# A change to a kernel

A Trainium2 kernel in Tile for eight cores. Each change is traced through the code before it is run; then its result is given, and at the end why.

## The reference

~~~python
import math
import jax, jax.numpy as jnp
from jax import lax
import numpy as np
D_MODEL = 1024
BATCH = 1
SEQ = 1024
DEPTH = 2
N_A_LAYERS = DEPTH // 2
N_B_LAYERS = DEPTH - N_A_LAYERS
CONV_WIDTH = 31
N_HEADS = 16
HEAD_DIM = D_MODEL // N_HEADS
D_FF = 4 * D_MODEL
D_PLE = 256
Q_BLOCK = 128
EPS = 1e-6
NEG_BIG = -1e30
kernel_name = "yoco_conformer_fox_hybrid"
def rmsnorm(x, g):
    xf = x.astype(jnp.float32)
    y = xf * lax.rsqrt(jnp.mean(xf * xf, axis=-1, keepdims=True) + EPS)
    return (y * g.astype(jnp.float32)).astype(x.dtype)
def layernorm(x, g, b):
    xf = x.astype(jnp.float32)
    mu = jnp.mean(xf, axis=-1, keepdims=True)
    xc = xf - mu
    var = jnp.mean(xc * xc, axis=-1, keepdims=True)
    y = xc * lax.rsqrt(var + EPS)
    return (y * g.astype(jnp.float32) + b.astype(jnp.float32)).astype(x.dtype)
def conformer_conv(hn, w_pw1, b_pw1, w_dw, b_dw, ln_g, ln_b, w_pw2, b_pw2):
    u = hn @ w_pw1 + b_pw1
    a, g = jnp.split(u, 2, axis=-1)
    u = a * jax.nn.sigmoid(g)
    kern = w_dw[:, None, :].astype(u.dtype)
    u = lax.conv_general_dilated(
        u, kern, window_strides=(1,), padding=((CONV_WIDTH - 1, 0),),
        dimension_numbers=("NWC", "WIO", "NWC"),
        feature_group_count=D_MODEL) + b_dw
    u = layernorm(u, ln_g, ln_b)
    u = jax.nn.silu(u)
    return u @ w_pw2 + b_pw2
def shared_kv(h, kv_norm, w_kvf, b_f):
    B, S, _ = h.shape
    u = rmsnorm(h, kv_norm) @ w_kvf
    k = u[..., :D_MODEL].reshape(B, S, N_HEADS, HEAD_DIM)
    v = u[..., D_MODEL:2 * D_MODEL].reshape(B, S, N_HEADS, HEAD_DIM)
    f_logit = (u[..., 2 * D_MODEL:] + b_f).astype(jnp.float32)
    log_f = jax.nn.log_sigmoid(f_logit)
    c = jnp.cumsum(log_f, axis=1)
    return k, v, jnp.transpose(c, (0, 2, 1))
def fox_attention(hn, w_q, w_o, k, v, c_bhs):
    B, S, _ = hn.shape
    nb = S // Q_BLOCK
    q = (hn @ w_q).reshape(B, S, N_HEADS, HEAD_DIM) * (HEAD_DIM ** -0.5)
    qb = jnp.transpose(q.reshape(B, nb, Q_BLOCK, N_HEADS, HEAD_DIM), (1, 0, 2, 3, 4))
    cb = jnp.transpose(c_bhs.reshape(B, N_HEADS, nb, Q_BLOCK), (2, 0, 1, 3))
    k_pos = jnp.arange(S)
    def one_block(args):
        q_blk, c_blk, i = args
        s = jnp.einsum("bqhd,bkhd->bhqk", q_blk, k,
                       preferred_element_type=jnp.float32)
        bias = c_blk[:, :, :, None] - c_bhs[:, :, None, :]
        q_pos = i * Q_BLOCK + jnp.arange(Q_BLOCK)
        causal = k_pos[None, :] <= q_pos[:, None]
        s = jnp.where(causal, s + bias, NEG_BIG)
        pr = jax.nn.softmax(s, axis=-1)
        return jnp.einsum("bhqk,bkhd->bqhd", pr.astype(v.dtype), v)
    o = lax.map(one_block, (qb, cb, jnp.arange(nb)))
    o = jnp.transpose(o, (1, 0, 2, 3, 4)).reshape(B, S, D_MODEL)
    return o @ w_o
def setup_float32(seed: int = 0) -> dict:
    key = jax.random.key(0)
    ks = jax.random.split(key, 32)
    f32 = jnp.float32
    nrm = lambda k, shape, scale: (jax.random.normal(k, shape, f32) * scale)
    gain = lambda k, shape: 1.0 + 0.05 * jax.random.normal(k, shape, f32)
    D = D_MODEL
    x = jax.random.normal(ks[0], (BATCH, SEQ, D), f32)
    p = jax.random.normal(ks[1], (DEPTH, BATCH, SEQ, D_PLE), f32)
    mix_norm = gain(ks[2], (DEPTH, D))
    conv_w_pw1 = nrm(ks[3], (N_A_LAYERS, D, 2 * D), D ** -0.5)
    conv_b_pw1 = nrm(ks[4], (N_A_LAYERS, 2 * D), 0.02)
    conv_w_dw = nrm(ks[5], (N_A_LAYERS, CONV_WIDTH, D), CONV_WIDTH ** -0.5)
    conv_b_dw = nrm(ks[6], (N_A_LAYERS, D), 0.02)
    conv_ln_g = gain(ks[7], (N_A_LAYERS, D))
    conv_ln_b = nrm(ks[8], (N_A_LAYERS, D), 0.02)
    conv_w_pw2 = nrm(ks[9], (N_A_LAYERS, D, D), 0.5 * D ** -0.5)
    conv_b_pw2 = nrm(ks[10], (N_A_LAYERS, D), 0.02)
    kv_norm = gain(ks[11], (D,))
    w_kvf = jnp.concatenate([
        nrm(ks[12], (D, 2 * D), D ** -0.5),
        nrm(ks[13], (D, N_HEADS), 0.1 * D ** -0.5),
    ], axis=1)
    b_f = jax.random.uniform(ks[14], (N_HEADS,), f32, 1.0, 6.0)
    attn_w_q = nrm(ks[15], (N_B_LAYERS, D, D), D ** -0.5)
    attn_w_o = nrm(ks[16], (N_B_LAYERS, D, D), 0.5 * D ** -0.5)
    ffn_norm = gain(ks[17], (DEPTH, D))
    ffn_w1 = nrm(ks[18], (DEPTH, D, D_FF), D ** -0.5)
    ffn_w2 = nrm(ks[19], (DEPTH, D_FF, D), 0.5 * D_FF ** -0.5)
    ple_norm = gain(ks[20], (DEPTH, D))
    ple_w_gate = nrm(ks[21], (DEPTH, D, D), D ** -0.5)
    ple_w_proj = nrm(ks[22], (DEPTH, D_PLE, D), 0.5 * D_PLE ** -0.5)
    final_norm = gain(ks[23], (D,))
    return {"x": x, "p": p, "mix_norm": mix_norm,
            "conv_w_pw1": conv_w_pw1, "conv_b_pw1": conv_b_pw1,
            "conv_w_dw": conv_w_dw, "conv_b_dw": conv_b_dw,
            "conv_ln_g": conv_ln_g, "conv_ln_b": conv_ln_b,
            "conv_w_pw2": conv_w_pw2, "conv_b_pw2": conv_b_pw2,
            "kv_norm": kv_norm, "w_kvf": w_kvf, "b_f": b_f,
            "attn_w_q": attn_w_q, "attn_w_o": attn_w_o,
            "ffn_norm": ffn_norm, "ffn_w1": ffn_w1, "ffn_w2": ffn_w2,
            "ple_norm": ple_norm, "ple_w_gate": ple_w_gate, "ple_w_proj": ple_w_proj,
            "final_norm": final_norm}
def reference_float32(x, p, mix_norm, conv_w_pw1, conv_b_pw1, conv_w_dw, conv_b_dw,
              conv_ln_g, conv_ln_b, conv_w_pw2, conv_b_pw2, kv_norm, w_kvf, b_f,
              attn_w_q, attn_w_o, ffn_norm, ffn_w1, ffn_w2, ple_norm, ple_w_gate,
              ple_w_proj, final_norm):
    h = x
    k = v = c_bhs = None
    for i in range(DEPTH):
        hn = rmsnorm(h, mix_norm[i])
        if i < N_A_LAYERS:
            h = h + conformer_conv(hn, conv_w_pw1[i], conv_b_pw1[i], conv_w_dw[i],
                                   conv_b_dw[i], conv_ln_g[i], conv_ln_b[i],
                                   conv_w_pw2[i], conv_b_pw2[i])
        else:
            j = i - N_A_LAYERS
            if j == 0:
                k, v, c_bhs = shared_kv(h, kv_norm, w_kvf, b_f)
            h = h + fox_attention(hn, attn_w_q[j], attn_w_o[j], k, v, c_bhs)
        hn = rmsnorm(h, ffn_norm[i])
        h = h + jnp.square(jax.nn.relu(hn @ ffn_w1[i])) @ ffn_w2[i]
        gate = jax.nn.sigmoid(rmsnorm(h, ple_norm[i]) @ ple_w_gate[i])
        h = h + gate * (p[i] @ ple_w_proj[i])
    return rmsnorm(h, final_norm)
_drawn_inputs = setup_float32
def setup_float32(seed=0):
    import zlib
    import numpy as np
    out = dict(_drawn_inputs(seed))
    spreads = {}
    factors = {'mix_norm': 3.218,
     'conv_b_pw1': 7.937,
     'conv_b_dw': 4.478,
     'conv_ln_g': 3.157,
     'conv_ln_b': 8.0,
     'conv_b_pw2': 2.761,
     'kv_norm': 6.634,
     'ple_norm': 8.0}
    for name, (base, spread) in spreads.items():
        noise = np.random.default_rng([zlib.crc32(name.encode()), seed]).standard_normal(out[name].shape)
        drawn = base * np.exp(spread * noise) if base else spread * noise
        out[name] = __import__('jax').numpy.asarray(drawn.astype(out[name].dtype))
    for name, factor in factors.items():
        out[name] = (out[name] * factor).astype(out[name].dtype)
    return out
def setup_inputs():
    return {k: jnp.asarray(v).astype(jnp.bfloat16) for k, v in setup_float32(0).items()}
def reference(**inputs):
    out = reference_float32(**{k: v.astype(jnp.float32) for k, v in inputs.items()})
    return jax.tree.map(lambda v: v.astype(jnp.bfloat16), out)
~~~

## The kernel

This version passes the check below. Parts that the changes do not touch are left out, as marked.

~~~python
import numpy as np
import ml_dtypes
import concourse.bass as bass
from concourse import mybir
from concourse.libnrt import PhysicalAddress, get_dma_mask_from_physical, logical_to_physical_core_id, TRN2_NUM_CORES_PER_NODE
dt = mybir.dt
BF = dt.bfloat16
FH = dt.float16
F32 = dt.float32
AF = mybir.ActivationFunctionType
ALU = mybir.AluOpType
AX = mybir.AxisListType
NODE = TRN2_NUM_CORES_PER_NODE
EPS = 1e-6
NEG = -1e30
R8 = ("core_a", "core_b", "hbm")
def input_shard_spec():
    return {
        "p": (None, None, R8, None),
        "ffn_w1": (None, None, "hbm"),
        "ffn_w2": (None, "hbm", None),
    }
def _mates(arm):
    first = arm.logical - arm.logical % 8
    return [logical_to_physical_core_id(first % NODE + r, arm.node_id_4, trn_type="TRN2") for r in range(8)]
def kernel(tc, ins, outs):
    nc = tc.nc
    out = outs[0]
    PE, V, A, P = nc.tensor, nc.vector, nc.scalar, nc.gpsimd
    bf = ml_dtypes.bfloat16
    eye = np.eye(128, dtype=np.float32)
    causal = np.where(np.arange(128)[None, :] <= np.arange(128)[:, None], 0.0, NEG).astype(np.float32)
    delta = np.tile(np.eye(32, dtype=np.float32), (4, 1))
    cst_np = np.concatenate([eye, causal, causal.T, delta], axis=1).astype(bf)
    cst_d = nc.inline_tensor(np.ascontiguousarray(cst_np), name="cst_bf")
    tri_np = 0.0625 * np.concatenate([np.triu(np.ones((128, 128), np.float32)), np.ones((128, 128), np.float32)], axis=1)
    tri_d = nc.inline_tensor(np.ascontiguousarray(tri_np.astype(np.float32)), name="cst_tri")
    NB = 9
    DEPTH = 3
    from contextlib import ExitStack
    with ExitStack() as es:
        sb = es.enter_context(tc.sbuf_pool(name="sb", bufs=1))
        wp = es.enter_context(tc.sbuf_pool(name="wp", bufs=NB))
        wk = es.enter_context(tc.sbuf_pool(name="wk", bufs=2))
        pools = {}
        def open_psum(name, bufs):
            pools["cm"] = tc.psum_pool(name=name, bufs=bufs, reuse_waits="tile")
            pools["p"] = pools["cm"].__enter__()
        def close_psum():
            pools["cm"].__exit__(None, None, None)
        open_psum("ps0", 8)
        es.enter_context(tc.manual_schedule())
        def bank(dtype=F32, tag="bank", bufs=None):
            kw = {} if bufs is None else {"bufs": bufs}
            return pools["p"].tile([128, 512 if dtype == F32 else 1024], dtype, name="bank", tag=tag, **kw)
        w3 = lambda ap: ap.rearrange("(k p) c -> p k c", p=128)
        chunks = []
        def add(key, shp, parts, gate=None):
            chunks.append((key, shp, parts, gate))
        def add_cols(key, ap, c0):
            v = w3(ap)[:, :, c0:c0 + 512]
            add(key, [128, 8, 512], [((slice(4 * i, 4 * i + 4), slice(None)), v[:, 4 * i:4 * i + 4, :]) for i in range(2)])
        def add_rows(key, ap, r0):
            v = ap[r0:r0 + 512, :].rearrange("(k p) c -> p k c", p=128)
            add(key, [128, 4, 1024], [((slice(2 * i, 2 * i + 2), slice(None)), v[:, 2 * i:2 * i + 2, :]) for i in range(2)])
        pw1 = w3(ins["conv_w_pw1"][0])
        for c in range(4):
            add(("pw1", c), [128, 8, 512], [((slice(None), slice(256 * i, 256 * i + 256)), pw1[:, :, 1024 * i + 256 * c:1024 * i + 256 * c + 256]) for i in range(2)])
        for c in range(2):
            add_cols(("p2", c), ins["conv_w_pw2"][0], 512 * c)
        def add_ffn(l):
            for c in range(4):
                add_cols(("w1", l, c), ins["ffn_w1"][l], 512 * c)
            v = ins["ple_w_proj"][l].rearrange("(k p) c -> p k c", p=128)
            add(("pj", l), [128, 2, 1024], [((slice(None), slice(None)), v)])
            for c in range(4):
                add_rows(("w2", l, c), ins["ffn_w2"][l], 512 * c)
            for c in range(2):
                add_cols(("wg", l, c), ins["ple_w_gate"][l], 512 * c)
        add_ffn(0)
        for nm in ("k", "q", "v"):
            for c in range(2):
                if nm == "q":
                    add_cols(("q", c), ins["attn_w_q"][0], 512 * c)
                else:
                    add_cols((nm, c), ins["w_kvf"], (0 if nm == "k" else 1024) + 512 * c)
        for c in range(2):
            add_cols(("wo", c), ins["attn_w_o"][0], 512 * c)
        add_ffn(1)
        order = [c[0] for c in chunks]
# ... lines 91 to 95 left out
        def dep(a, b):
            tc.add_manual_dep(a.ins, b.ins.name, mybir.DependencyInfo(mybir.DependencyClass.Sync, mybir.DependencyReason.DATA), reason="pace")
        def load_upto(n):
            while pos[0] < min(n, len(chunks)):
                key, shp, parts, _ = chunks[pos[0]]
                t = wp.tile(shp, BF, name="w", tag="w")
                for (ks, cs), src in parts:
                    d = nc.sync.dma_start(out=t[:, ks, cs], in_=src)
                    if len(issued) >= DEPTH:
                        dep(d, issued[-DEPTH])
# ... lines 106 to 112 left out
        LIMIT = [4]
        def W(key):
            load_upto(min(order.index(key) + NB, LIMIT[0]))
            return loaded[key]
        half = sb.tile([128, 1], F32, name="half")
        V.memset(half[:], -0.5)
        epst = sb.tile([128, 1], F32, name="epst")
        V.memset(epst[:], EPS)
        junk = sb.tile([128, 1024], BF, name="junk")
        def act_table(f):
            A.activation(junk[:, 0:1], half[:], f)
        act_table(AF.Sigmoid)
        wsrc = sb.tile([128, 512], BF, name="wsrc")
        V.memset(wsrc[:], 0.0)
        def warm(n):
            b = bank()
            for i in range(n):
                PE.matmul(b[:], lhsT=wsrc[:, 0:128], rhs=wsrc[:], start=True, stop=True)
        warm(3)
        x = sb.tile([128, 1024], BF, name="x")
        xh = sb.tile([32, 1024], BF, name="xh")
        pid = nc.sync.partition_id()
        nc.sync.dma_start(out=x[:], in_=ins["x"][0, bass.ds(pid * 128, 128), :])
        nc.sync.dma_start(out=xh[:], in_=ins["x"][0, bass.ds((pid + 7) % 8 * 128 + 96, 32), :])
        cst = sb.tile([128, 416], BF, name="cst")
        rows1 = sb.tile([32, 128], BF, name="rows1")
        rows2 = sb.tile([56, 128], BF, name="rows2")
        r2 = lambda ap: ap.rearrange("(a b) -> a b", b=128)
        r3 = lambda ap: ap.rearrange("l (a b) -> (l a) b", b=128)
        nc.sync.dma_start(out=cst[:], in_=cst_d[:])
        A.dma_start(out=rows1[0:16, :], in_=r3(ins["mix_norm"]))
        A.dma_start(out=rows1[16:32, :], in_=r2(ins["conv_b_pw1"][0]))
        wdw = sb.tile([31, 1024], BF, name="wdw")
        A.dma_start(out=wdw[:], in_=ins["conv_w_dw"][0])
        bdw = sb.tile([1, 1024], BF, name="bdw")
        bp2 = sb.tile([1, 1024], BF, name="bp2")
        ptok = sb.tile([128, 2, 256], BF, name="ptok")
        wf = sb.tile([128, 8, 16], BF, name="wf")
        bfb = sb.tile([128, 16], BF, name="bfb")
        tri = sb.tile([128, 256], F32, name="tri")
        fnb = sb.tile([128, 1024], BF, name="fnb")
        S_ = nc.sync.dma_start
        small += [
            lambda: None,
            lambda: S_(out=bdw[:], in_=ins["conv_b_dw"][0:1, :]),
            lambda: S_(out=rows2[0:8, :], in_=r2(ins["conv_ln_g"][0])),
            lambda: S_(out=rows2[8:16, :], in_=r2(ins["conv_ln_b"][0])),
            lambda: S_(out=rows2[24:40, :], in_=r3(ins["ffn_norm"])),
            lambda: S_(out=rows2[40:56, :], in_=r3(ins["ple_norm"])),
            lambda: (S_(out=rows2[16:24, :], in_=r2(ins["kv_norm"][:])), S_(out=bp2[:], in_=ins["conv_b_pw2"][0:1, :])),
            lambda: S_(out=ptok[:], in_=ins["p"][:, 0].rearrange("l t c -> t l c")),
            lambda: S_(out=wf[:], in_=w3(ins["w_kvf"])[:, :, 2048:2064]),
            lambda: S_(out=bfb[:], in_=ins["b_f"][:].partition_broadcast(128)),
            lambda: S_(out=tri[:], in_=tri_d[:]),
            lambda: S_(out=fnb[:], in_=ins["final_norm"][:].partition_broadcast(128)),
        ]
        ident = cst[:, 0:128]
        maskS = cst[:, 128:256]
        maskT = cst[:, 256:384]
        dl = cst[:, 384:416]
        identh = sb.tile([128, 128], FH, name="identh")
        onesf = tri[:, 128:256]
        load_upto(2)
        M = sb.tile([128, 32, 156], FH, name="M")
        V.memset(M[:, :, 155:156], 0.0)
        uT = sb.tile([128, 8, 160], FH, name="uT")
        kaug = [sb.tile([128, 1024], FH, name=f"kaug{i}") for i in range(2)]
        QA = sb.tile([128, 2, 1024], FH, name="QA")
        qaug = [QA[:, i, :] for i in range(2)]
        vaug = sb.tile([128, 8, 2, 65], FH, name="vaug")
        V.memset(vaug[:, :, :, 64:65], 1.0)
        X1 = sb.tile([128, 64 + 48], FH, name="X1")
        P.memset(X1[:], 0.0)
        X2 = sb.tile([128, 64 + 80], FH, name="X2")
        P.memset(X2[:], 16.0)
        onesr = sb.tile([1, 128], BF, name="onesr")
        P.memset(onesr[:], 1.0)
        fpad = sb.tile([128, 24], F32, name="fpad")
        V.memset(fpad[:, 0:8], 0.0)
        frecv = fpad[:, 8:24].rearrange("p (r n) -> p r n", n=2)
        fsc = [sb.tile([128, 24], F32, name=f"fsc{i}") for i in range(3)]
        for t in fsc:
            V.memset(t[:, 0:8], 0.0)
        orecv = sb.tile([128, 8, 128], FH, name="orecv")
        hTo = [sb.tile([128, 8, 128], FH, name=f"hTo{l}") for l in range(2)]
        prt = [sb.tile([128, 1024], BF, name=f"prt{l}") for l in range(2)]
        fin = sb.tile([128, 6, 1024], BF, name="fin")
        relay = sb.tile([128, 1024], BF, name="relay")
        h = sb.tile([128, 1024], FH, name="h")
        c1_ = sb.tile([128, 32], F32, name="c1_")
        c2_ = sb.tile([128, 56], F32, name="c2_")
# ... lines 204 to 207 left out
        def bcast(moves, recvs):
            s = sems.pop(0)
            tot = 0
            for (out_ap, in_ap, kw) in moves:
                tot += cc.remote_dma_broadcast_einops(out_ap, in_ap, remote_sem=s, **kw)
            return lambda: cc.wait_inc(s, tot, acquire=recvs)
        def pair(dst, src):
            s = sems.pop(0)
            for arm in tc.SwitchCoreId([mybir.EngineType.Pool], n=NODE):
                me = arm.logical % 8
                pa = PhysicalAddress.from_phys(_mates(arm)[me ^ 1])
                cc.remote_dma(dst, src, remote_sem=s, pid=pa.pnc, routing_id=pa.rid, dma_engine_mask=0xffff)
            return lambda: cc.wait_inc(s, 16, acquire=[dst])
        def p2p(me, ms_, to, dst, src, sem, n=None):
            m = get_dma_mask_from_physical(ms_[me], ms_[to])
            es_ = [e for e in range(16) if m >> e & 1][:n]
            pa = PhysicalAddress.from_phys(ms_[to])
            cc.remote_dma(dst, src, remote_sem=sem, pid=pa.pnc, routing_id=pa.rid, dma_engine_mask=sum(1 << e for e in es_))
        hmask = sb.tile([128, 1], F32, name="hmask")
        for arm in tc.SwitchCoreId([mybir.EngineType.Pool], n=NODE):
            P.memset(hmask[:], 0.0 if arm.logical % 8 == 0 else 1.0)
        def rstd_of(a, b, name):
            t = wk.tile([128, 1], F32, name="var", tag="var" + name)
            P.tensor_tensor(t[:], a, b, ALU.add)
            r = wk.tile([128, 1], F32, name="rstd", tag="rstd" + name)
            P.tensor_tensor(r[:], t[:], half[:], ALU.pow)
            return r
        def square(src, name, scale=1.0 / 32.0):
            ms = wk.tile([128, 1], F32, name="ms", tag="ms" + name)
            n = src.shape[-1]
            A.activation(junk[:, 0:n], src, AF.Square, scale=scale, accum_out=ms[:])
            return ms
        def mse(parts, eps, name):
            t = wk.tile([128, 1], F32, name="mse", tag="mse" + name)
            if len(parts) == 1:
                V.tensor_scalar(t[:], parts[0][:], eps, None, ALU.add)
            else:
                V.tensor_scalar(t[:], parts[0][:], parts[1][:], eps, ALU.add, ALU.add)
            return t
        def tblk(src, ks, dtype=FH):
            bs = []
            for par in range(2):
                b = bank(dtype)
                bs.append(b)
                for i, k in enumerate(ks[par::2]):
                    PE.transpose(b[:, 128 * i:128 * i + 128], src[:, 128 * k:128 * k + 128], identh[:] if dtype == FH else ident)
            return bs
        def evac(dst, src, g, on_act):
            if on_act:
                if g is None:
                    A.copy(dst, src)
                else:
                    A.activation(dst, src, AF.Copy, scale=g)
            else:
                if g is None:
                    V.tensor_copy(dst, src)
                else:
                    V.tensor_scalar(dst, src, g, None, ALU.mult)
        def tevac(bs, ks, pairs):
            for d, g in pairs:
                for i in range(len(ks) // 2):
                    for par in range(2):
                        k = ks[2 * i + par]
                        evac(d[:, k, :], bs[par][:, 128 * i:128 * i + 128], None if g is None else g[:, k:k + 1], par == 0)
        LO, HI, H4, H6 = range(0, 4), range(4, 8), range(4, 6), range(6, 8)
        tp = bank(BF)
        V.tensor_copy(identh[:], ident)
        PE.transpose(tp[:, 0:32], rows1[:], ident[0:32, 0:32])
        warm(4)
        ms = sb.tile([128, 2], F32, name="msx")
        V.memset(ms[:], 0.0)
        A.activation(junk[:], x[:], AF.Square, scale=1.0 / 32.0, accum_out=ms[:, 0:1])
        A.activation(junk[0:32, :], xh[:], AF.Square, scale=1.0 / 32.0, accum_out=ms[0:32, 1:2])
        half2 = sb.tile([128, 2], F32, name="half2")
        V.memset(half2[:], -0.5)
        rsx = sb.tile([128, 2], F32, name="rsx")
        P.tensor_scalar(ms[:], ms[:], EPS, None, ALU.add)
        P.tensor_tensor(rsx[:], ms[:], half2[:], ALU.pow)
        V.tensor_copy(c1_[:], tp[:, 0:32])
        mix = [c1_[:, 0:8], c1_[:, 8:16]]
        bpw1 = c1_[:, 16:32]
        xn = wk.tile([128, 1024], FH, name="hn", tag="hn", bufs=1)
        xnh = sb.tile([32, 1024], FH, name="xnh")
        xT = sb.tile([128, 8, 160], FH, name="xT")
        V.tensor_scalar(xn[:, 0:512], x[:, 0:512], rsx[:, 0:1], None, ALU.mult)
        V.tensor_scalar(xnh[:], xh[:], rsx[0:32, 1:2], None, ALU.mult)
        V.tensor_scalar(xn[:, 512:1024], x[:, 512:1024], rsx[:, 0:1], None, ALU.mult)
        wps = bank(BF)
        for k in range(8):
            PE.transpose(wps[:, 32 * k:32 * k + 31], wdw[:, 128 * k:128 * k + 128], ident[0:31, 0:31])
        for ks in (LO, HI):
            bs = [bank(FH), bank(FH)]
            for k in ks:
                o = 160 * (k % 4 // 2)
                PE.transpose(bs[k % 2][:, o:o + 32], xnh[:, 128 * k:128 * k + 128], identh[0:32, 0:32])
                PE.transpose(bs[k % 2][:, o + 32:o + 160], xn[:, 128 * k:128 * k + 128], identh[:])
            for k in ks:
                o = 160 * (k % 4 // 2)
                evac(xT[:, k, :], bs[k % 2][:, o:o + 160], mix[0][:, k:k + 1], k % 2 == 0)
        wT0 = sb.tile([128, 8, 32], BF, name="wT0")
        P.memset(wT0[:], 0.0)
        dlf = sb.tile([128, 32], F32, name="dlf")
        P.tensor_copy(dlf[:], dl)
        V.tensor_copy(wT0[:, :, 0:31], wps[:, 0:256].rearrange("p (k t) -> p k t", k=8)[:, :, 0:31])
        wT = sb.tile([128, 8, 4, 8], BF, name="wT")
        for j in range(4):
            for q in range(4):
                (V if q else P).tensor_copy(wT[32 * j:32 * j + 32, :, q, :], wT0[32 * q:32 * q + 32].rearrange("p k (m j) -> p k m j", j=4)[:, :, :, j])
        Sd = [wp.tile([128, 32, 128], BF, name="w", tag="w") for _ in range(2)]
        Sv = lambda q, m: Sd[q // 16][:, :, 8 * (q % 16) + m]
        wTf = wT[:].rearrange("p k q m -> p (k q m)")
        def stationary(qu):
            for c in range(32):
                o = Sd[qu // 2][:, c, 64 * (qu % 2):64 * (qu % 2) + 64]
                a = wTf[:, 64 * qu:64 * qu + 64]
                if c % 4 < 3:
                    V.tensor_scalar(o, a, dlf[:, c:c + 1], None, ALU.mult)
                else:
                    A.activation(o, a, AF.Copy, scale=dlf[:, c:c + 1])
        def expand(b0, b1, engines):
            V.tensor_scalar(uT[:, b0:b1, 0:32], uT[:, b0:b1, 0:32], hmask[:], None, ALU.mult)
            for i, (q, j) in enumerate((q, j) for q in range(4) for j in range(4)):
                n = 156 if j < 3 else 155
                o = M[32 * j:32 * j + 32, 4 * b0 + q:4 * b1:4, 0:n]
                a = uT[32 * q:32 * q + 32, b0:b1, j + 2:j + 2 + n]
                e = engines[i % len(engines)]
                (A.copy if e is A else e.tensor_copy)(o, a)
        cvb = []
        st6 = sb.tile([128, 4, 6], F32, name="st6")
        def conv(c):
            b = bank()
            cvb.append(b[:, 0:256])
            PE.matmul(b[:, 0:256], lhsT=onesr[:], rhs=bdw[:, 256 * c:256 * c + 256], start=True, stop=False, skip_group_check=True)
            for q in range(8 * c, 8 * c + 8):
                o = 32 * (q - 8 * c)
                for m in range(8):
                    PE.matmul(b[:, o:o + 32], lhsT=M[:, q, 4 * m:4 * m + 128], rhs=Sv(q, m), start=False, stop=(m == 7), skip_group_check=True)
            V.bn_stats(st6[:, c, :], b[:, 0:256])
        stationary(0)
        for c in range(4):
            w = W(("pw1", c))
            bs = [bank(), bank()]
            for o in (0, 1, 2, 3):
                for k in range(8):
                    PE.matmul(bs[o % 2][:, 160 * (o // 2):160 * (o // 2) + 160], lhsT=w[:, k, 128 * o:128 * o + 128], rhs=xT[:, k, :], start=(k == 0), stop=(k == 7))
            for u in range(2):
                j = 2 * c + u
                sg = wk.tile([128, 160], FH, name="sg", tag="sg")
                A.activation(sg[:], bs[u][:, 160:320], AF.Sigmoid, bias=bpw1[:, 8 + j:9 + j])
                V.scalar_tensor_tensor(uT[:, j, :], bs[u][:, 0:160], bpw1[:, j:j + 1], sg[:], ALU.add, ALU.mult)
                if c == 3:
                    expand(j, j + 1, [V, A, V, P])
            if c < 3:
                expand(2 * c, 2 * c + 2, [V, A, V, P, V])
                stationary(c + 1)
            if c > 0:
                conv(c - 1)
        conv(3)
        act_table(AF.Silu)
        LIMIT[0] = order.index(("wo", 0))
        W(("p2", 0))
        tp = bank(BF)
        PE.transpose(tp[:, 0:56], rows2[:], ident[0:56, 0:56])
        V.tensor_copy(c2_[:], tp[:, 0:56])
        gc = lambda r0: c2_[:, r0:r0 + 8]
        lng, lnb, kvn = gc(0), gc(8), gc(16)
        ffnn = [gc(24), gc(32)]
        plen = [gc(40), gc(48)]
        warm(8)
        mv = sb.tile([128, 2], F32, name="mv")
        V.bn_aggr(mv[:], st6[:])
        rs = rstd_of(mv[:, 1:2], epst[:], "ln")
        nmr = sb.tile([128, 1], F32, name="nmr")
        V.scalar_tensor_tensor(nmr[:], mv[:, 0:1], -1.0, rs[:], ALU.mult, ALU.mult)
        z = wk.tile([128, 1024], FH, name="hn", tag="hn", bufs=1)
        for i in range(4):
            o = z[:, 256 * i:256 * i + 256]
            if i % 2 == 0:
                V.tensor_scalar(o, cvb[i], mv[:, 0:1], rs[:], ALU.subtract, ALU.mult)
            else:
                A.activation(o, cvb[i], AF.Identity, scale=rs[:], bias=nmr[:])
        yT = wk.tile([128, 8, 128], FH, name="hT", tag="hT")
        for ks in (LO, HI):
            b = bank(FH)
            for i, k in enumerate(ks):
                PE.transpose(b[:, 128 * i:128 * i + 128], z[:, 128 * k:128 * k + 128], identh[:])
            for i, k in enumerate(ks):
                A.activation(yT[:, k, :], b[:, 128 * i:128 * i + 128], AF.Silu, scale=lng[:, k:k + 1], bias=lnb[:, k:k + 1])
        halves = [slice(0, 512), slice(512, 1024)]
        def mm_tok(c0, c1, lhs, wsf, mid=None, at=None, bias=None):
            b = bank()
            n, o, w = c0 // 512, c0 % 512, c1 - c0
            ws = wsf(n)
            if bias is not None:
                PE.matmul(b[:, 0:w], lhsT=onesr[:], rhs=bias[:, c0:c1], start=True, stop=False)
            for i, (l_, w_) in enumerate(zip(lhs, ws)):
                if mid is not None and i == at:
                    mid()
                PE.matmul(b[:, 0:w], lhsT=l_, rhs=w_[:, o:o + w], start=(i == 0 and bias is None), stop=(i == len(lhs) - 1))
            return b
        def linear_h(lhs, wsf, upd, gs, bias=None):
            hT = wk.tile([128, 8, 128], FH, name="hT", tag="hT")
            nk = len(lhs)
            piece = lambda ks: lambda: tevac(tblk(h, ks), ks, [(hT, gs)])
            upd(slice(0, 512), mm_tok(0, 512, lhs, wsf, bias=bias))
            upd(slice(512, 768), mm_tok(512, 768, lhs, wsf, piece(LO), nk - 1, bias=bias))
            upd(slice(768, 1024), mm_tok(768, 1024, lhs, wsf, piece(H4), nk - 2 if nk == 8 else nk - 4, bias=bias))
            piece(H6)()
            return hT
        def upd_add(res):
            def f(sl, b):
                for o in range(0, sl.stop - sl.start, 256):
                    c = slice(sl.start + o, sl.start + o + 256)
                    V.tensor_tensor(h[:, c], b[:, o:o + 256], res[:, c], ALU.add)
            return f
        hT = linear_h([yT[:, k, :] for k in range(8)], lambda n: [W(("p2", n))[:, k, :] for k in range(8)], upd_add(x), ffnn[0], bias=bp2)
        ppr = sb.tile([128, 2, 1024], FH, name="ppr")
        def proj_t(l):
            b = bank(BF)
            pT = wk.tile([128, 2, 128], BF, name="pT", tag="pT", bufs=1)
            for k in range(2):
                PE.transpose(b[:, 128 * k:128 * k + 128], ptok[:, l, 128 * k:128 * (k + 1)], ident)
            V.tensor_copy(pT[:].rearrange("p k t -> p (k t)"), b[:, 0:256])
            return pT
        def proj(l, pT):
            for n in range(2):
                b = bank()
                for k in range(2):
                    PE.matmul(b[:], lhsT=pT[:, k, :], rhs=W(("pj", l))[:, k, halves[n]], start=(k == 0), stop=(k == 1))
                V.tensor_scalar(ppr[:, l, halves[n]], b[:], 0.5, None, ALU.mult)
        def ffn(l, hT, gs2):
            arrive = pair(hTo[l][:], hT[:])
            ms = [square(h[:, halves[n]], f"f{n}") for n in range(2)]
            t = mse(ms, EPS, "f")
            r2_ = wk.tile([128, 1], F32, name="r2", tag="r2")
            if l == 0:
# ... lines 444 to 449 left out
            hid = [wk.tile([128, 16, 128], BF, name=f"hid{i}", tag=f"hid{i}", bufs=1) for i in range(2)]
            for who in range(2):
                src = hT if who == 0 else hTo[l]
                if who == 1:
                    pT = proj_t(l)
                    arrive()
                for c in range(4):
                    w = W(("w1", l, c))
                    b = bank()
                    if who == 0 and c == 0:
                        for kr in (LO, H4, H6):
                            for f in range(4):
                                for k in kr:
                                    PE.matmul(b[:, 128 * f:128 * f + 128], lhsT=w[:, k, 128 * f:128 * f + 128], rhs=src[:, k, :], start=(k == 0 and f == 0), stop=(k == 7 and f == 3), skip_group_check=True)
                    else:
                        for f in range(4):
                            for k in range(8):
                                PE.matmul(b[:, 128 * f:128 * f + 128], lhsT=w[:, k, 128 * f:128 * f + 128], rhs=src[:, k, :], start=(k == 0), stop=(k == 7))
                    rl = wk.tile([128, 512], F32, name="rl", tag="rl")
                    A.activation(rl[:], b[:], AF.Relu)
                    V.tensor_tensor(hid[who][:, 4 * c:4 * c + 4, :].rearrange("p f t -> p (f t)"), rl[:], b[:], ALU.mult)
            proj(l, pT)
            w2 = lambda n: [W(("w2", l, f // 4))[:, f % 4, halves[n]] for f in range(16)]
            psend = wk.tile([128, 1024], BF, name="psend", tag="psend", bufs=1)
            for n in range(2):
# ... lines 475 to 477 left out
            hp = wk.tile([128, 1024], F32, name="hp", tag="hp", bufs=1)
            first = [True]
            def upd(sl, b):
                if first[0]:
                    first[0] = False
                    arrive()
                    for q in range(2):
                        V.scalar_tensor_tensor(hp[:, halves[q]], prt[l][:, halves[q]], r2_[:], h[:, halves[q]], ALU.mult, ALU.add)
                for o in range(0, sl.stop - sl.start, 256):
                    c = slice(sl.start + o, sl.start + o + 256)
                    V.scalar_tensor_tensor(h[:, c], b[:, o:o + 256], r2_[:], hp[:, c], ALU.mult, ALU.add)
            gT = linear_h([hid[0][:, f, :] for f in range(16)], w2, upd, plen[l])
            ms = [square(h[:, halves[n]], f"g{n}", scale=1.0 / 16.0) for n in range(2)]
            V.tensor_scalar(ms[0][:], ms[0][:], 4 * EPS, None, ALU.add)
            rs = rstd_of(ms[1][:], ms[0][:], "g")
            hbase = wk.tile([128, 1024], FH, name="hn", tag="hn", bufs=1)
            for n in range(2):
                V.tensor_tensor(hbase[:, halves[n]], h[:, halves[n]], ppr[:, l, halves[n]], ALU.add)
            wg = lambda n: [W(("wg", l, n))[:, k, :] for k in range(8)]
            lhs = [gT[:, k, :] for k in range(8)]
            late = []
            for (c0, c1) in ((0, 512), (512, 768), (768, 1024)):
                b = mm_tok(c0, c1, lhs, wg)
                cs = [slice(c, c + 256) for c in range(c0, c1, 256)]
                sgs = []
                for q, sl in enumerate(cs):
                    sg = wk.tile([128, 256], FH, name="gsg", tag=f"gsg{q}")
                    A.activation(sg[:], b[:, 256 * q:256 * q + 256], AF.Tanh, scale=rs[:])
                    sgs.append(sg)
                for f in late:
                    f()
                for q, sl in enumerate(cs):
                    gp = wk.tile([128, 256], FH, name="gp", tag="gp")
                    V.tensor_tensor(gp[:], sgs[q][:], ppr[:, l, sl], ALU.mult)
                    V.tensor_tensor(h[:, sl], hbase[:, sl], gp[:], ALU.add)
                late = [lambda sl=sl: gs2(sl, sl.start // 256) for sl in cs]
            for f in late:
                f()
        msq = []
        ffn(0, hT, lambda sl, q: msq.append(square(h[:, sl], f"q{q}")))
        hk = sb.tile([128, 8, 128], FH, name="hk")
        hq = sb.tile([128, 8, 128], FH, name="hq")
        mq = sb.tile([128, 8], F32, name="mq")
        P.tensor_scalar(mq[:], mix[1], 0.125, None, ALU.mult)
        bl = []
        for ks in (LO, H4, H6):
            bl.append((tblk(h, ks), ks))
            tevac(*bl[-1], [(hk, kvn)])
            if ks != H6:
                warm(5)
        V.tensor_scalar(msq[0][:], msq[0][:], msq[1][:], EPS, ALU.add, ALU.add)
        V.tensor_tensor(msq[0][:], msq[0][:], msq[2][:], ALU.add)
        rs = rstd_of(msq[3][:], msq[0][:], "k")
        dgf = sb.tile([128, 128], F32, name="dgf")
        V.tensor_scalar(dgf[:], ident, rs[:], 16.0, ALU.mult, ALU.mult)
        b = bank()
        for k in range(8):
            PE.matmul(b[:, 0:16], lhsT=hk[:, k, :], rhs=wf[:, k, :], start=(k == 0), stop=(k == 7))
        bk = []
        for c in range(2):
            w = W(("k", c))
            b2 = bank()
            bk.append(b2)
            for j in range(4):
                for k in range(8):
                    PE.matmul(b2[:, 128 * j:128 * j + 128], lhsT=w[:, k, 128 * j:128 * j + 128], rhs=hk[:, k, :], start=(k == 0), stop=(k == 7))
                if c == 1 and j == 1:
                    brb = bank()
                    PE.matmul(brb[:, 0:128], lhsT=onesf, rhs=dgf[:], start=True, stop=True)
        for bb, ks in bl:
            tevac(bb, ks, [(hq, mq)])
        rbc = sb.tile([128, 128], F32, name="rbc")
        V.tensor_copy(rbc[:], brb[:, 0:128])
        fl = sb.tile([128, 16], F32, name="fl")
        V.scalar_tensor_tensor(fl[:], b[:, 0:16], rs[:], bfb[:], ALU.mult, ALU.add)
        fs = sb.tile([128, 16], F32, name="fs")
# ... lines 554 to 556 left out
        def feat_out(nm, banks, dst):
            snd = sb.tile([128, 8, 128], FH, name="snd" + nm)
            for c in range(2):
                V.tensor_tensor(snd[:, 4 * c:4 * c + 4, :], banks[c][:].rearrange("p (a t) -> p a t", a=4), rbc[:].unsqueeze(1).to_broadcast([128, 4, 128]), ALU.mult)
            return bcast([(dst[hd][0:64, :].rearrange("p (r t) -> p r t", r=8), snd[64 * hd:64 * hd + 64], dict(rearrange="R p S t -> S p R t")) for hd in range(2)], [dst[0][0:64, :], dst[1][0:64, :]])
# ... lines 562 to 580 left out
        c1 = sb.tile([128, 16], F32, name="c1")
        c2 = sb.tile([128, 16], F32, name="c2")
# ... lines 583 to 587 left out
        vs = sb.tile([128, 8, 128], FH, name="vs")
        def vproj(c, b, k0, k1):
            w = W(("v", c))
            for k in range(k0, k1):
                PE.matmul(b[:], lhsT=hk[:, k, :], rhs=w[:, k, :], start=(k == 0), stop=(k == 7))
            if k1 == 8:
                A.activation(vs[:, 4 * c:4 * c + 4, :].rearrange("p a t -> p (a t)"), b[:], AF.Copy, scale=rs[:])
# ... lines 595 to 607 left out
        osend = wk.tile([128, 8, 128], FH, name="sd", tag="sd", bufs=1)
        X2v = X2[:, 64:144].rearrange("p (a b) -> p a b", b=5)
        QB = list(range(7, -1, -1))
        nms = {}
        def smm(b, o, qb, hd, c0, n):
            last = c0 + n == 128 * (qb + 1)
            PE.matmul(b[:, o:o + n], lhsT=qaug[hd][:, 128 * qb:128 * qb + 128], rhs=kaug[hd][:, c0:c0 + n], start=True, stop=not last)
            if last:
                PE.matmul(b[:, o + n - 128:o + n], lhsT=ident, rhs=maskS, start=False, stop=True)
        def spass(n, hd):
            qb = QB[n]
            L = 128 * (qb + 1)
            if n not in nms:
                nms[n] = wk.tile([128, 2, 2], F32, name="nm", tag="nm", bufs=3)
# ... lines 622 to 635 left out
            mx = wk.tile([128, 2], F32, name="mx", tag="mx")
# ... lines 637 to 643 left out
        def mrow(n):
            b = bank(tag="m", bufs=1)
            for e in range(2):
                i = 2 * n + e
                PE.matmul(b[0:69, 128 * e:128 * e + 128], lhsT=X2[:, 5 * i:5 * i + 69], rhs=identh[:], start=True, stop=True)
            qb = QB[n]
            A.copy(QA[64:69, :, 128 * qb:128 * qb + 128], b[64:69, 0:256].rearrange("p (e t) -> p e t", e=2))
        pts = {}
        def tmm(b, o, qb, hd, kb):
            PE.matmul(b[:, o:o + 128], lhsT=kaug[hd][:, 128 * kb:128 * kb + 128], rhs=qaug[hd][:, 128 * qb:128 * qb + 128], start=True, stop=kb != qb)
            if kb == qb:
                PE.matmul(b[:, o:o + 128], lhsT=ident, rhs=maskT, start=False, stop=True)
        def tpass(n, hd):
            qb = QB[n]
            nk = qb + 1
            if n not in pts:
                pts[n] = wk.tile([128, 2, 8, 128], FH, name="pt", tag="pt")
# ... lines 661 to 674 left out
        def pvpass(n):
            qb = QB[n]
            b = bank(tag="o", bufs=1)
            for e in range(2):
                for kb in range(qb + 1):
                    PE.matmul(b[:, 65 * e:65 * e + 65], lhsT=pts[n][:, e, kb, :], rhs=vaug[:, kb, e, :], start=(kb == 0), stop=(kb == qb))
            bv_ = b[:, 0:130].rearrange("p (e d) -> p e d", e=2)
            rc = wk.tile([128, 2], F32, name="rc", tag="rc")
            V.reciprocal(rc[:], bv_[:, :, 64])
            V.tensor_tensor(osend[:, qb, :].rearrange("p (e d) -> p e d", e=2), bv_[:, :, 0:64], rc[:].unsqueeze(2).to_broadcast([128, 2, 64]), ALU.mult)
        parts = lambda n: [None] if QB[n] < 2 else [0, 1]
        sq_ = [(n, e) for n in range(8) for e in parts(n)]
        def S(k=1):
            for _ in range(k):
                if sq_:
                    spass(*sq_.pop(0))
# ... lines 691 to 721 left out
        oT = wk.tile([128, 8, 128], FH, name="hT", tag="hT")
# ... lines 723 to 726 left out
        y0 = sb.tile([128, 1024], FH, name="y0")
        y = sb.tile([128, 1024], BF, name="y")
        def fin1(sl, q):
            msf.append(square(h[:, sl], f"e{q}"))
            V.tensor_tensor(y0[:, sl], h[:, sl], fnb[:, sl], ALU.mult)
            if q == 2:
                V.tensor_scalar(msf[0][:], msf[0][:], msf[1][:], EPS, ALU.add, ALU.add)
                V.tensor_tensor(msf[0][:], msf[0][:], msf[2][:], ALU.add)
# ... lines 735 to 777 left out
~~~

## The check

Each version is built for the chip and then run in the instruction-level simulator with its race detector on. The run must end, and the outputs must be finite and agree with the reference within bounds. A version can fail by a data race, a semaphore race, a deadlock, NaN or inf, wrong values, a read of memory that it has not written, or a refusal by the build. The simulator fills memory that was never written with NaN and refuses most reads of bytes that still belong to an earlier tile. Tile gives a tile its slot at its first write; tiles of one tag take their slots in the order in which the code first writes them, while other ready work may be reordered; a deadlock over slots is found when the kernel is built. The race detector takes semaphore waits and drains, with what follows from them, as order. Queue order serves between TensorE's matmuls and transposes, except in the row-tile case below; on another engine it does not order a compute instruction's write after an earlier compute instruction's read, whatever the distance. It also counts as data races, when nothing orders them, two engines on one PSUM bank and 32-partition quadrant, reads included; two matmuls from different row tiles of one tiling mode into one bank and quadrant; and two Pool instructions in which different Q7 cores both read or both write the same 16 partitions, the cores being counted from each operand's start partition. A wait on an engine's compute instruction covers its earlier compute instructions. Most reads of SBUF or PSUM bytes last written under another tensor's name are refused, padding included.

## Change 1, to the kernel above

~~~diff
--- before.py
+++ after.py
@@ -31,7 +31,11 @@
     eye = np.eye(128, dtype=np.float32)
     causal = np.where(np.arange(128)[None, :] <= np.arange(128)[:, None], 0.0, NEG).astype(np.float32)
     delta = np.tile(np.eye(32, dtype=np.float32), (4, 1))
-    cst_np = np.concatenate([eye, causal, causal.T, delta], axis=1).astype(bf)
+    taps = np.zeros((128, 12), np.float32)
+    for t in range(31):
+        taps[t, t // 4] = 1.0
+        taps[t, 8 + t % 4] = 1.0
+    cst_np = np.concatenate([eye, causal, causal.T, delta, taps], axis=1).astype(bf)
     cst_d = nc.inline_tensor(np.ascontiguousarray(cst_np), name="cst_bf")
     tri_np = 0.0625 * np.concatenate([np.triu(np.ones((128, 128), np.float32)), np.ones((128, 128), np.float32)], axis=1)
     tri_d = nc.inline_tensor(np.ascontiguousarray(tri_np.astype(np.float32)), name="cst_tri")
@@ -119,6 +123,7 @@
         epst = sb.tile([128, 1], F32, name="epst")
         V.memset(epst[:], EPS)
         junk = sb.tile([128, 1024], BF, name="junk")
+        junkh = wk.tile([128, 1024], F32, name="hp", tag="hp", bufs=1)
         def act_table(f):
             A.activation(junk[:, 0:1], half[:], f)
         act_table(AF.Sigmoid)
@@ -131,19 +136,19 @@
         warm(3)
         x = sb.tile([128, 1024], BF, name="x")
         xh = sb.tile([32, 1024], BF, name="xh")
-        pid = nc.sync.partition_id()
-        nc.sync.dma_start(out=x[:], in_=ins["x"][0, bass.ds(pid * 128, 128), :])
-        nc.sync.dma_start(out=xh[:], in_=ins["x"][0, bass.ds((pid + 7) % 8 * 128 + 96, 32), :])
-        cst = sb.tile([128, 416], BF, name="cst")
+        cst = sb.tile([128, 428], BF, name="cst")
         rows1 = sb.tile([32, 128], BF, name="rows1")
         rows2 = sb.tile([56, 128], BF, name="rows2")
         r2 = lambda ap: ap.rearrange("(a b) -> a b", b=128)
         r3 = lambda ap: ap.rearrange("l (a b) -> (l a) b", b=128)
         nc.sync.dma_start(out=cst[:], in_=cst_d[:])
+        wdw = sb.tile([31, 1024], BF, name="wdw")
+        A.dma_start(out=wdw[:], in_=ins["conv_w_dw"][0])
         A.dma_start(out=rows1[0:16, :], in_=r3(ins["mix_norm"]))
         A.dma_start(out=rows1[16:32, :], in_=r2(ins["conv_b_pw1"][0]))
-        wdw = sb.tile([31, 1024], BF, name="wdw")
-        A.dma_start(out=wdw[:], in_=ins["conv_w_dw"][0])
+        pid = nc.sync.partition_id()
+        nc.sync.dma_start(out=x[:], in_=ins["x"][0, bass.ds(pid * 128, 128), :])
+        nc.sync.dma_start(out=xh[:], in_=ins["x"][0, bass.ds((pid + 7) % 8 * 128 + 96, 32), :])
         bdw = sb.tile([1, 1024], BF, name="bdw")
         bp2 = sb.tile([1, 1024], BF, name="bp2")
         ptok = sb.tile([128, 2, 256], BF, name="ptok")
@@ -155,6 +160,8 @@
         small += [
             lambda: None,
             lambda: S_(out=bdw[:], in_=ins["conv_b_dw"][0:1, :]),
+            lambda: None,
+            lambda: None,
             lambda: S_(out=rows2[0:8, :], in_=r2(ins["conv_ln_g"][0])),
             lambda: S_(out=rows2[8:16, :], in_=r2(ins["conv_ln_b"][0])),
             lambda: S_(out=rows2[24:40, :], in_=r3(ins["ffn_norm"])),
@@ -273,11 +280,16 @@
         tp = bank(BF)
         V.tensor_copy(identh[:], ident)
         PE.transpose(tp[:, 0:32], rows1[:], ident[0:32, 0:32])
-        warm(4)
+        warm(2)
+        mk = sb.tile([31, 4], F32, name="mk")
+        V.tensor_copy(mk[:], cst[0:31, 424:428])
+        wdj = wp.tile([128, 32, 4, 32], BF, name="w", tag="w")
+        for j, e in enumerate((V, V, P, V)):
+            e.tensor_scalar(wdj[0:31, :, j, :], wdw[:].rearrange("t (a c) -> t a c", c=32), mk[:, j:j + 1], None, ALU.mult)
         ms = sb.tile([128, 2], F32, name="msx")
         V.memset(ms[:], 0.0)
         A.activation(junk[:], x[:], AF.Square, scale=1.0 / 32.0, accum_out=ms[:, 0:1])
-        A.activation(junk[0:32, :], xh[:], AF.Square, scale=1.0 / 32.0, accum_out=ms[0:32, 1:2])
+        V.tensor_tensor_reduce(junkh[0:32, :], xh[:], xh[:], 1.0 / 1024.0, 0.0, ALU.mult, ALU.add, ms[0:32, 1:2])
         half2 = sb.tile([128, 2], F32, name="half2")
         V.memset(half2[:], -0.5)
         rsx = sb.tile([128, 2], F32, name="rsx")
@@ -292,9 +304,10 @@
         V.tensor_scalar(xn[:, 0:512], x[:, 0:512], rsx[:, 0:1], None, ALU.mult)
         V.tensor_scalar(xnh[:], xh[:], rsx[0:32, 1:2], None, ALU.mult)
         V.tensor_scalar(xn[:, 512:1024], x[:, 512:1024], rsx[:, 0:1], None, ALU.mult)
-        wps = bank(BF)
-        for k in range(8):
-            PE.transpose(wps[:, 32 * k:32 * k + 31], wdw[:, 128 * k:128 * k + 128], ident[0:31, 0:31])
+        wps = bank()
+        for a in range(32):
+            PE.matmul(wps[:, 8 * a:8 * a + 8], lhsT=wdj[0:31, a].rearrange("t j c -> t (j c)"), rhs=cst[0:31, 416:424], start=True, stop=True)
+        warm(4)
         for ks in (LO, HI):
             bs = [bank(FH), bank(FH)]
             for k in ks:
@@ -304,26 +317,19 @@
             for k in ks:
                 o = 160 * (k % 4 // 2)
                 evac(xT[:, k, :], bs[k % 2][:, o:o + 160], mix[0][:, k:k + 1], k % 2 == 0)
-        wT0 = sb.tile([128, 8, 32], BF, name="wT0")
-        P.memset(wT0[:], 0.0)
         dlf = sb.tile([128, 32], F32, name="dlf")
         P.tensor_copy(dlf[:], dl)
-        V.tensor_copy(wT0[:, :, 0:31], wps[:, 0:256].rearrange("p (k t) -> p k t", k=8)[:, :, 0:31])
-        wT = sb.tile([128, 8, 4, 8], BF, name="wT")
-        for j in range(4):
-            for q in range(4):
-                (V if q else P).tensor_copy(wT[32 * j:32 * j + 32, :, q, :], wT0[32 * q:32 * q + 32].rearrange("p k (m j) -> p k m j", j=4)[:, :, :, j])
+        wT = sb.tile([128, 256], BF, name="wT")
+        V.tensor_copy(wT[:], wps[:, 0:256])
         Sd = [wp.tile([128, 32, 128], BF, name="w", tag="w") for _ in range(2)]
         Sv = lambda q, m: Sd[q // 16][:, :, 8 * (q % 16) + m]
-        wTf = wT[:].rearrange("p k q m -> p (k q m)")
-        def stationary(qu):
-            for c in range(32):
-                o = Sd[qu // 2][:, c, 64 * (qu % 2):64 * (qu % 2) + 64]
-                a = wTf[:, 64 * qu:64 * qu + 64]
-                if c % 4 < 3:
-                    V.tensor_scalar(o, a, dlf[:, c:c + 1], None, ALU.mult)
-                else:
-                    A.activation(o, a, AF.Copy, scale=dlf[:, c:c + 1])
+        def stationary(hf):
+            a = wT[:, 128 * hf:128 * hf + 128]
+            for e, c0, c1 in ((V, 0, 14), (P, 14, 24)):
+                n = c1 - c0
+                e.tensor_tensor(Sd[hf][:, c0:c1, :], a.unsqueeze(1).to_broadcast([128, n, 128]), dl[:, c0:c1].unsqueeze(2).to_broadcast([128, n, 128]), ALU.mult)
+            for c in range(24, 32):
+                A.activation(Sd[hf][:, c, :], a, AF.Copy, scale=dlf[:, c:c + 1])
         def expand(b0, b1, engines):
             V.tensor_scalar(uT[:, b0:b1, 0:32], uT[:, b0:b1, 0:32], hmask[:], None, ALU.mult)
             for i, (q, j) in enumerate((q, j) for q in range(4) for j in range(4)):
@@ -344,6 +350,7 @@
                     PE.matmul(b[:, o:o + 32], lhsT=M[:, q, 4 * m:4 * m + 128], rhs=Sv(q, m), start=False, stop=(m == 7), skip_group_check=True)
             V.bn_stats(st6[:, c, :], b[:, 0:256])
         stationary(0)
+        stationary(1)
         for c in range(4):
             w = W(("pw1", c))
             bs = [bank(), bank()]
@@ -359,16 +366,15 @@
                     expand(j, j + 1, [V, A, V, P])
             if c < 3:
                 expand(2 * c, 2 * c + 2, [V, A, V, P, V])
-                stationary(c + 1)
             if c > 0:
                 conv(c - 1)
-        conv(3)
-        act_table(AF.Silu)
         LIMIT[0] = order.index(("wo", 0))
         W(("p2", 0))
         tp = bank(BF)
         PE.transpose(tp[:, 0:56], rows2[:], ident[0:56, 0:56])
         V.tensor_copy(c2_[:], tp[:, 0:56])
+        conv(3)
+        act_table(AF.Silu)
         gc = lambda r0: c2_[:, r0:r0 + 8]
         lng, lnb, kvn = gc(0), gc(8), gc(16)
         ffnn = [gc(24), gc(32)]
~~~

### Trace

1. The hunks in order.
   - `taps` [128,12] widens `cst_np` from 416 to 428 columns.
   - `junkh` is a new tile, [128,1024] F32, tag "hp" (one buffer) of `wk`.
   - `cst` becomes 428 wide. The `wdw` load moves ahead of `rows1`, and the `x`/`xh` loads move after `cst`.
   - `small` gains two `lambda: None` after `bdw`.
   - `warm(4)` becomes `warm(2)`. `mk` [31,4] and `wdj` (pool `wp`, tag "w") are added, and the square sum of `xh` goes from ScalarE to VectorE.
   - `wps` becomes an F32 bank filled by 32 matmuls, then `warm(4)`.
   - `wT0` and the sixteen copies go. `wT` is [128,256], and `stationary(hf)` uses V, P and A.
   - `stationary(1)` moves ahead of the loop, and the later calls go.
   - `conv(3)` moves behind `W(("p2", 0))` and the `rows2` transpose.

2. Constants. Row t<31 of `taps` has a 1 at t//4 (0..7) and one at 8+t%4 (8..11). In `cst` these are columns 416..423 and 424..427. `dl` stays at 384:416. `mk` copies `cst[0:31, 424:428]`, so mk[t,j] is 1 when t%4==j. Tap 30 gives m=7, j=2. 0 and 1 are exact in bf16. The one DMA of `cst[:]` writes all 428 columns.

3. `wdj` contents. `wdj[0:31, :, j, :]` receives `wdw` viewed as (t, a, c) with c=32, times mk[:,j]. The shapes are [31,32,32] on both sides. j=0,1,3 run on V and j=2 on P, so all four j are written. Are partitions 31..127, never written, read? The only reader is `wdj[0:31, a]`, so no. Pool takes SBUF operands that all start at partition 0, so a core's share is the same 16 partitions in input, scalar and output.

4. Matmuls into `wps`. lhsT is [31,128] with column 32j+c, rhs is [31,8], and the output is columns 8a..8a+7.
   - Value: sum over t of wdw[t,32a+c]·[t%4==j]·[t//4==m] = wdw[4m+j, 32a+c].
   - a=0 fills 0..7, a=16 fills 128..135, a=31 fills 248..255, so `wps[:, 0:256]` is fully written before the copy.
   - m=7, j=3 would be tap 31, which is absent, so the result is 0, as the old zeroed `wT0` gave.
   - Each has `start=True`, which clears the bits of the whole bank. The Trainium skill's PSUM page states that this clears bits and not data. Each column is written once with no later accumulation, so nothing is lost.
   - The old order was wT[32j+c, k, q, m] = tap 4m+j of channel 128k+32q+c, flat column 8(4k+q)+m. With a=4k+q this equals the new layout.

5. `stationary(hf)`. Old quarter qu wrote `Sd[qu//2]` columns 64·(qu%2).. from `wTf` 64qu... Two quarters make the 128 columns from 128·hf. The new ranges 0..13 (V), 14..23 (P), 24..31 (A) cover c 0..31 with no overlap. The product with `dl[:, c]` (p%32==c) matches the scale by `dlf[:, c]`. Operands are [128,n,128] SBUF views with zero steps on reads only. Both VectorE inputs start at partition 0, so the different-quadrant case does not arise. P's output covers all 128 partitions in both calls with one core mapping. `dlf` is written before A reads it, and `wT` before all three read it. `Sv(q, m)` indexes as before.

6. `ms`. `V.memset(ms[:])` precedes both sums. A writes column 0 on 128 partitions and V writes column 1 on 0..31, so the bytes differ. Scale 1/1024 on xh·xh equals the old (xh/32)² sum. Output and accumulator are F32, so no low-precision accumulation appears. The builder's signature is not shown, but the operand order reads as output, two inputs, scale, initial value, two ops, accumulator.

7. `junkh` shares the single slot of "hp" with `hp` of `ffn`. Does a later reader meet the name `junkh`? `upd` writes `hp` in both halves before `hp[:, c]` is read, and the slot frees after the one V instruction that writes `junkh`. Each byte of `hp` carries its own name when read.

8. Tag "w", nine slots of 8192 B; `wdj` is 32·4·32·2 = 8192 B, the same. First writes: pw1 0, pw1 1 (`load_upto(2)`), wdj, Sd0, Sd1, pw1 2, pw1 3: seven, all free. `W(("p2",0))` allows min(4+9, LIMIT)=13 chunks: p2 0 and 1 take slots eight and nine. Chunks 6, 7, 8 need releases from pw1 0, pw1 1, wdj, whose readers precede in PE order. Chunk 10 would take Sd0 (conv 0 and 1), and chunk 12 Sd1, read last by `conv(3)`, which is now written after this load.

9. Is that a cycle? Sync would wait for `conv(3)`. What does `conv(3)` wait for? `M` and `Sd1`, `bdw`, and, ahead on PE, the transpose of `rows2`. Part of `load_upto` is left out; if one `small` entry goes with each chunk, `bdw` is entry 1 and the `rows2` parts are entries 4 to 8, so the last goes with chunk 8, before any wait on Sd1. V's `c2_` copy waits only on that transpose. So no edge returns to sync. A load that waits on a tile read later in the code already exists: with `who == 0`, `W(("w1",0,1))` allows 16 chunks, and chunk 15 takes the slot of w1 0, read again with `who == 1`. Such a wait resolves because PE's work proceeds without it.

10. `small` entries against first reads. `bp2` rides entry 8 and `linear_h` reads it afterwards. `ptok` is entry 9, before `proj_t`. `wf`, `bfb`, `tri` are 10..12, within the 13 chunks. `fnb` is 13, issued by a later `W`, read in `fin1`. Under the same assumption every first read follows its write.

11. PSUM tag "bank", eight slots. At the tail `cvb[0..2]` are held until `z`, then `tp` and `cvb[3]`: five. The warm banks are freed after PE. The old `tp` for `rows1` is held over `warm(2)`, `wps`, `warm(4)` and the `xT` banks, and is freed by `c1_`; at most eight live tiles are never all held by readers waiting behind each other, since `c1_` needs only `rows1`. `wps` and its reader V are ordered by the data.

12. Moved DMAs. `wdw` and `cst` precede their readers, and `x`/`xh` keep their own tiles. SBUF growth is 24 B of `cst` and small `mk`, against the freed `wT0` of 512 B. No space concern follows.

13. Weighing. The layout algebra agrees, every read region is written, and pool reuse carries its own waits. The riskiest new access is chunk 12's load against `conv(3)`'s late read of Sd1. It closes because the `rows2` transpose and `bdw` depend on earlier entries only. Remaining doubt lies in the left-out part of `load_upto` and in builder checks of the new reduce. The forecast is a pass.

Verdict before the run: it passes the check (chance of passing: 83 in 100).

### Result

The version passed the check.

## Why change 1 passed

A near version produced NaN or inf:

~~~text
concourse.bass_interp.WorkerFailure: Worker process crashed during simulation: 1 (exit code 1), 2 (exit code 1), 3 (exit code 1), 4 (exit code 1), 5 (exit code 1), 6 (exit code 1), 7 (exit code 1), 8 (exit code 1)
Worker 1 raised bass_rust.NonfiniteError: bank_893 has 1024 nan elements, 14.285714285714285%
(The other workers' errors are in this exception's `raised`, and on stderr.)
~~~

From that version to this one:

~~~diff
--- before.py
+++ after.py
@@ -369,4 +369,6 @@
             if c > 0:
                 conv(c - 1)
+        LIMIT[0] = order.index(("wo", 0))
+        W(("p2", 0))
         tp = bank(BF)
         PE.transpose(tp[:, 0:56], rows2[:], ident[0:56, 0:56])
@@ -374,6 +376,4 @@
         conv(3)
         act_table(AF.Silu)
-        LIMIT[0] = order.index(("wo", 0))
-        W(("p2", 0))
         gc = lambda r0: c2_[:, r0:r0 + 8]
         lng, lnb, kvn = gc(0), gc(8), gc(16)
~~~

The easiest place to break was the transpose of `rows2`. Its rows are filled by entries of `small`, issued from `load_upto`. The two added `lambda: None` entries move `rows2[16:24, :]` (with `bp2`) from entry 6 to entry 8.

Until `LIMIT[0] = order.index(("wo", 0))`, the limit of 4 lets only the four pw1 chunks load. `W(("p2", 0))`, now allowed min(4+9, 23) = 13 chunks, stands before `PE.transpose(tp[:, 0:56], rows2[:], ident[0:56, 0:56])`. The loads are thus traced first and the transpose waits for them.

In the near version both lines stood after `act_table(AF.Silu)`, so the transpose was traced before that write. The message fits: 128·56 = 7168 elements, of which 1024 = 128·8 are NaN, so eight rows of `rows2` were missing. These are likely `rows2[16:24, :]`: entries 0 to 7 would then have gone out with four chunks, two per chunk. The issuing lines are left out.

The deciding rule comes from the code, the stated simulator behaviour and the message: a read traced before its writer has no wait on it, and the simulator fills memory that was never written with NaN, which this transpose carried into the bank. The kernel before change 1 also kept `W(("p2", 0))` ahead of the transpose. `conv(3)` after the load closes no cycle in the run.

On a chip. No chip run of this version is shown, and a pass in the simulator leaves that open.

The trace in hindsight. The forecast was right. Steps 8 and 9 decided it: 13 chunks are allowed before the transpose, and nothing the transpose needs waits for `conv(3)`. The order that the near version broke was covered only inside the cycle test; step 10 checks `bp2` of the same entry and the buffers of later entries, not `rows2`, and step 13 ranks chunk 12's load as the riskiest.

Steps 9 and 10 rest on a guess, "if one `small` entry goes with each chunk". The near version's count likely shows two: eight entries with four chunks. The conclusion survives, since entry 8 then goes with chunk 4. By that count step 10 would be wrong that `fnb`, entry 13, waits for a later `W`: it would go with chunk 6.

Step 11, "`c1_` needs only `rows1`", is false: that transpose also reads `ident`, from `cst`. The step also has the old `tp` held over the `xT` banks, but its last reader, the copy into `c1_`, stands on VectorE ahead of `xn` and `xnh`, which their transposes read. Its claim about eight live tiles was asserted, not counted. The pass settles the slot and reduce-builder doubts.

To carry over. When loads issued through a paced helper are delayed or a read of their buffer is moved, count which entries have been issued at that point of the code and check that every row read is among them.
